# A change to a kernel

A Trainium2 kernel in raw Bass. Each change is traced through the code before it is run; then its result is given, and at the end why.

## The inputs

From the reference program:

~~~python
D_MODEL = 1024
BATCH = 1
SEQ = 512
DEPTH = 2
CHUNK = 64
Q_BLOCK = 128
N_A_LAYERS = DEPTH // 2
N_B_LAYERS = DEPTH - N_A_LAYERS
A_HEADS = 8
A_HEAD_DIM = D_MODEL // (2 * A_HEADS)
B_HEADS = 16
B_HEAD_DIM = D_MODEL // B_HEADS
LEFT_CHUNKS = 8
BAND_CHUNKS = LEFT_CHUNKS + 1
MAX_REL_DIST = 256
D_FF = -(-8 * D_MODEL // (3 * 256)) * 256
ROPE_THETA = 10000.0
LN_EPS = 1e-5
SUBLN_EPS = 1e-5
DEEPNORM_ALPHA = (2 * DEPTH) ** 0.25
DEEPNORM_BETA = (8 * DEPTH) ** -0.25
N_META = 16
EPS = 1e-6
HG_HEADS = 4
HG_DIM = 128
HG_WIDTH = HG_HEADS * HG_DIM
RET_HEADS = 4
RET_DK = 32
RET_DV = 64
RET_QK_WIDTH = RET_HEADS * RET_DK
RET_V_WIDTH = RET_HEADS * RET_DV
ROPE_BASE = 10000.0
LRU_WIDTH = 256
LRU_BLOCKS = 4
LRU_BLOCK = LRU_WIDTH // LRU_BLOCKS
LRU_CONV = 4
LRU_C = 8.0
D_MIX = HG_WIDTH + RET_V_WIDTH + LRU_WIDTH
IN_COLS = sum(IN_SIZES)
IN_SPLITS = tuple(int(s) for s in np.cumsum(IN_SIZES)[:-1])
D_FF_2 = 2816
FFN_CONV = 3
_drawn_inputs = setup_inputs
def setup_inputs(seed=0):
    out = dict(first_inputs(seed))
    for name, value in second_inputs(seed + 1).items():
        if name != "x":
            out[name + "_2"] = value
    return out
def setup_inputs(seed=0):
    import zlib
    import numpy as np
    out = dict(_drawn_inputs(seed))
    spreads = {}
    factors = {'a_subln_g': 4.776,
     'b_rel_bias': 4.545,
     'hg_lb_logits_2': 8.0,
     'hg_norm_g_2': 4.875,
     'ret_norm_g_2': 6.869,
     'lru_gate_a_b_2': 64.0,
     'lru_gate_i_b_2': 33.25,
     'norm_ffn_g_2': 2.955,
     'ffn_conv_b_2': 5.587,
     'final_norm_g_2': 8.014,
     'lru_conv_b_2': 5.985}
    for name, (base, spread) in spreads.items():
        noise = np.random.default_rng([zlib.crc32(name.encode()), seed]).standard_normal(out[name].shape)
        drawn = base * np.exp(spread * noise) if base else spread * noise
        out[name] = __import__('jax').numpy.asarray(drawn.astype(out[name].dtype))
    for name, factor in factors.items():
        out[name] = (out[name] * factor).astype(out[name].dtype)
    return out
~~~

## The kernel

This version passes the check below. Parts that the changes do not touch are left out, as marked.

~~~python
import math
from contextlib import ExitStack
import numpy as np
import concourse.bass as bass
from concourse import mybir
D = 1024
T = 528
META = 16
FF = 2816
NF = FF // 128
ALPHA = 4.0 ** 0.25
RAW = 3
NS = 3
NEG = -1.0e30
def unit_plan():
    plan = []
    def cols(name, c, nk=8, k0=0):
        plan.append((name, k0, nk, c, 128))
    def wide(name, c):
        plan.append((name, 0, 4, c, 256))
        plan.append((name, 4, 4, c, 256))
    def ffn(win, wout):
        for m in range(NF):
            cols(win, 128 * m)
            cols(win, FF + 128 * m)
        for m in range(8):
            for k0, nk in ((0, 8), (8, 8), (16, 6)):
                cols(wout, 128 * m, nk, k0)
# ... lines 29 to 62 left out
def param_columns():
    at, n = {}, 0
    for name, k in (("ln_g", 32), ("ln_b", 32), ("subln", 1), ("lam", 256), ("nmix", 16), ("nffn", 16),
                    ("nfin", 8), ("lb", 8), ("hgn", 2), ("retn", 2), ("lcw", 16), ("lcb", 4), ("gab", 4),
                    ("gib", 4), ("lru", 4), ("fcw", 264), ("fcb", 88)):
        at[name] = n
        n += k
    return at, n
CI, CM, CG, CB, CPA, CPR, CE = 0, 128, 256, 384, 512, 640, 768
CN = 772
class Tok:
    def __init__(self, eng):
        self.eng, self.used, self.sem, self.val = eng, False, None, 0
def flatten(w):
    if isinstance(w, (list, tuple)):
        for x in w:
            yield from flatten(x)
    elif w is not None:
        yield w
def do(method, *args, **named):
    return method, args, named
class Queue:
    def __init__(self, name):
        self.name, self.items = name, []
        self.last = None
    def __call__(self, what, *waits):
        flat = list(flatten(waits))
        for w in flat:
            w.used = True
        t = Tok(self.name)
        self.items.append((what, flat, t))
        self.last = t
        return t
def build(nc, wts, xT, mT, pp, cst, cstm, tA, tR, dt_h, biasT, gates, out):
    F = mybir.dt.float32
    R = mybir.dt.float32r
    U8 = mybir.dt.uint8
    ALU = mybir.AluOpType
    ACT = mybir.ActivationFunctionType
    AX = mybir.AxisListType
    plan = unit_plan()
    pc, npp = param_columns()
    pe, act, dve, pool, sp = (Queue(n) for n in ("pe", "act", "dve", "pool", "sp"))
    ctx = ExitStack()
    with ctx:
        def sb(name, shape, dt=F, c=ctx):
            return c.enter_context(nc.sbuf_tensor(name, shape, dt))
        X = sb("X", [128, 8, T])
        XH = sb("XH", [128, 8, T], R)
        XL = sb("XL", [128, 8, T], R)
        raw = sb("raw", [128, RAW, 2048])
        WH = sb("WH", [128, NS, 1024], R)
        WL = sb("WL", [128, NS, 1024], R)
        PP = sb("PP", [128, npp])
        C = sb("C", [128, CN])
        rstd = sb("rstd", [128, T])
        small = sb("small", [128, 64])
        P = ctx.enter_context(nc.psum_tensor("P", [128, 4096], F))
        sems = {n: ctx.enter_context(nc.semaphore("s_" + n)) for n in ("pe", "act", "dve", "pool")}
        raw_sem = [ctx.enter_context(nc.semaphore(f"s_raw{i}")) for i in range(RAW)]
        out_sem = ctx.enter_context(nc.semaphore("s_out"))
        nload = [0]
        issue = {"sp": nc.sync.dma_start, "act": nc.scalar.dma_start, "pool": nc.gpsimd.dma_start}
        def load(queue, dst, src, *waits):
            s = ctx.enter_context(nc.semaphore(f"s_ld{nload[0]}"))
            nload[0] += 1
            t = queue(do(issue[queue.name], dst, src), *waits)
            t.used, t.sem, t.val = False, s, 16
            return t
# ... lines 132 to 135 left out
        perm_a = C[:, CPA:CPA + 128]
        perm_r = C[:, CPR:CPR + 128]
        mask_uv = sb("mask_uv", [1, 192], mybir.dt.bfloat16)
        mask_u = mask_uv[:, 0:128]
        mask_v = mask_uv[:, 128:192]
        eps5 = C[:, CE:CE + 1]
        eps6 = C[:, CE + 1:CE + 2]
        def par(name, i, n=1):
            return PP[:, pc[name] + i:pc[name] + i + n]
        ld_x = [load(act, X[:, k, META:T], xT[:, k, :]) for k in range(8)]
        ld_c = load(pool, C[:, :], cst)
        ld_p = load(pool, PP[:, :], pp)
# ... lines 148 to 152 left out
        def one(b):
            return P[:, 512 * b:512 * b + 512], [(512 * b, META, T)], [b]
        def two(p):
            a = 1024 * p + 248
            return P[:, a:a + T], [(a, 0, 264), (a + 264, 264, T)], [2 * p, 2 * p + 1]
        def take(banks):
            w = [t for b in banks for t in bank_free[b]]
            return w
        def release(banks, *toks):
            for b in banks:
                bank_free[b] = list(toks)
# ... lines 164 to 167 left out
        st = {"conv": 0, "cur": -1, "load": 0, "share": False}
        def length(u):
            return plan[u][2] * plan[u][4]
        def load_chunks(upto):
            while st["load"] <= upto and 2 * st["load"] < len(plan):
                c = st["load"]
                n = length(2 * c) + length(2 * c + 1)
                s = c % RAW
                t = sp(do(nc.sync.dma_start, raw[:, s, 0:n], wts[c, :, 0:n]),
                       raw_done.get(c - RAW))
                t.sem, t.val = raw_sem[s], 16 * (c // RAW + 1)
                raw_tok[c] = t
                st["load"] += 1
        def convert(u):
# ... lines 182 to 189 left out
            else:
                tl = dve(do(nc.vector.tensor_tensor, WL[:, s, 0:n], src, WH[:, s, 0:n].bitcast(F), ALU.subtract), th)
            conv[u] = [th, tl]
            raw_done.setdefault(c, []).append(tl)
        def need(u):
            while st["conv"] <= u:
                convert(st["conv"])
                st["conv"] += 1
        def run_ahead():
            while st["conv"] < min(len(plan), st["cur"] + NS):
                convert(st["conv"])
                st["conv"] += 1
        background = []
        def step():
            if background:
                g = background.pop(0)
                try:
                    next(g)
                    background.append(g)
                except StopIteration:
                    pass
        def drain():
            while background:
                step()
        pace = {"rate": 0.6, "due": 0.0}
        def tick(w=1.0):
            pace["due"] = min(pace["due"] + w * pace["rate"], 3.0)
            while pace["due"] >= 1.0:
                pace["due"] -= 1.0
                step()
        def product(units, xh, xl, xready, region, lo_col=0):
            ap, segs, banks = region
            w0 = take(banks)
            kt = 0
            total = sum(plan[u][2] for u in units)
            for u in units:
                need(u)
                s = u % NS
                wt = conv[u]
                for k in range(plan[u][2]):
                    for i, (wb, xb) in enumerate(((WL, xh), (WH, xl), (WH, xh))):
                        for a, c0, c1 in segs:
                            first = kt == 0 and i == 0
                            lastm = kt == total - 1 and i == 2
                            t = pe(do(nc.tensor.matmul, P[:, a:a + c1 - c0], wb[:, s, 128 * k:128 * k + 128],
                                            xb[:, kt, c0 - lo_col:c1 - lo_col], start=first, stop=lastm),
                                   w0, wt, xready[kt])
                            w0, wt = None, None
                    kt += 1
                    tick()
                pe_done[u] = t
                st["cur"] = u
                run_ahead()
            return t
# ... lines 244 to 280 left out
        def units(n):
            u = unit[0]
            unit[0] += n
            return list(range(u, u + n))
        def ones_sum(m, src, region, first, last, waits, lo_col=0):
            ap, segs, banks = region
            for a, c0, c1 in segs:
                t = pe(do(nc.tensor.matmul, P[:, a:a + c1 - c0], m, src[:, c0 - lo_col:c1 - lo_col],
                                                             start=first, stop=last), waits)
            return t
        def inv_root(dst, src, eps, waits):
            a = act(do(nc.scalar.activation, dst, src, ACT.Ln, bias=eps), waits)
            return a, act(do(nc.scalar.activation, dst, dst, ACT.Exp, scale=-0.5), a)
        def split(src, h, l, waits, hw):
            th = act(do(nc.scalar.activation, h, src, ACT.Copy), waits, hw)
            tl = dve(do(nc.vector.tensor_tensor, l, src, h.bitcast(F), ALU.subtract), th, waits, hw)
            return th, tl
        tmp = [sb(f"tmp{i}", [128, T]) for i in range(4)]
        tmp_free = [[] for _ in range(4)]
        tmp_at = [0]
        def temp():
            i = tmp_at[0] % 4
            tmp_at[0] += 1
            return i, tmp[i], tmp_free[i]
        C1 = slice(META, T)
        xr = [None] * 8
        x_done = [[ld_x, ld_m, ld_c, ld_p]] * 8
        need(0)
        for k in range(8):
            th, tl = split(X[:, k, C1], XH[:, k, C1], XL[:, k, C1], [ld_x[k]], None)
            xr[k] = [th, tl]
            if k in (1, 3):
                need((k + 1) // 2)
        def residual_ln(l, j, tiles):
            g0 = pc["ln_g"] + 16 * l + 8 * j
            b0 = pc["ln_b"] + 16 * l + 8 * j
            mean = one(6)
            var = one(7)
            evac, last = [], None
            pend = []
            def sum_tile(m):
                w = [evac[m], ld_c] + (take(mean[2]) if m == 0 else [])
                return ones_sum(ones_mean, X[:, m, :], mean, m == 0, m == 7, w)
            for m in range(8):
                r = one(m % 3)
                t = tiles(m, r)
                v = dve(do(nc.vector.scalar_tensor_tensor, X[:, m, C1], X[:, m, C1], float(ALPHA), r[0],
                                                                   ALU.mult, ALU.add), t, x_done[m])
                release(r[2], v)
                evac.append(v)
                if m >= 1:
                    tm = sum_tile(m - 1)
            tm = sum_tile(7)
            wv = take(var[2])
            cen = []
            for m in range(8):
                c = dve(do(nc.vector.tensor_tensor, X[:, m, C1], X[:, m, C1], mean[0], ALU.subtract), tm, evac[m])
                cen.append(c)
                i, q, fr = temp()
                s = act(do(nc.scalar.activation, q[:, C1], X[:, m, C1], ACT.Square), c, fr)
                tv = ones_sum(ones_mean, q, var, m == 0, m == 7, [s] + wv)
                wv = []
                tmp_free[i] = [tv]
            release(mean[2], cen[-1])
            tl_, te = inv_root(rstd[:, C1], var[0], eps5, [tv, ld_c, rstd_free])
            release(var[2], tl_)
            dn = []
            for m in range(8):
                i, q, fr = temp()
                a = dve(do(nc.vector.tensor_tensor, q[:, C1], X[:, m, C1], rstd[:, C1], ALU.mult), te, cen[m], fr)
                h = act(do(nc.scalar.activation, XH[:, m, C1], q[:, C1], ACT.Identity, bias=PP[:, b0 + m:b0 + m + 1],
                                                         scale=PP[:, g0 + m:g0 + m + 1]), a, x_read)
                f = act(do(nc.scalar.activation, X[:, m, C1], q[:, C1], ACT.Identity, bias=PP[:, b0 + m:b0 + m + 1],
                                                         scale=PP[:, g0 + m:g0 + m + 1]), a)
                d = dve(do(nc.vector.tensor_tensor, XL[:, m, C1], X[:, m, C1], XH[:, m, C1].bitcast(F), ALU.subtract), f, h, x_read)
                tmp_free[i] = [f]
                x_done[m] = [f, d, h]
                xr[m] = [h, d]
            rstd_free[:] = [a]
        rstd_free = []
        x_read = []
        def phase_fence():
            return [q.last for q in (pe, act, dve)]
        ph = ExitStack()
        QT = [sb(f"QT{i}", [128, 2, 512], F, ph) for i in range(2)]
        KT = [sb(f"KT{i}", [128, 2, 512], F, ph) for i in range(2)]
        VN = [sb(f"VN{i}", [128, 4, 256], F, ph) for i in range(2)]
        OH = sb("OH", [128, 8, 512], R, ph)
        OL = sb("OL", [128, 8, 512], R, ph)
# ... lines 370 to 372 left out
        aTs = [sb(f"aT{i}", [128, 4, 512], F, ph) for i in range(2)]
        ld_t = load(pool, cosA[:, :, :], tA)
        lv = PP[:, pc["lam"]:pc["lam"] + 256]
        t0 = dve(do(nc.vector.tensor_tensor, qraw[0][:, 0:64], lv[:, 0:64], lv[:, 64:128], ALU.mult), ld_p)
        t1 = dve(do(nc.vector.tensor_tensor, qraw[0][:, 64:128], lv[:, 128:192], lv[:, 192:256], ALU.mult), ld_p)
        t2 = dve(do(nc.vector.tensor_reduce, small[:, 0:2], qraw[0][:, 0:128].rearrange("p (a b) -> p a b", a=2), AX.X, ALU.add), t0, t1)
        t3 = act(do(nc.scalar.activation, small[:, 0:2], small[:, 0:2], ACT.Exp), t2)
        t4 = dve(do(nc.vector.tensor_tensor, small[:, 2:3], small[:, 1:2], small[:, 0:1], ALU.subtract), t3)
        lam_init = 0.8 - 0.6 * math.exp(0.0)
        neglam = dve(do(nc.vector.tensor_scalar, small[:, 2:3], small[:, 2:3], -lam_init, None, ALU.add), t4)
        g8 = dve(do(nc.vector.tensor_scalar, small[:, 3:4], par("subln", 0), 1.0 - lam_init, None, ALU.mult), ld_p)
        qraw_free = [[t2], []]
        nrope = [0]
        def rope_tile(region, t, dst, dst_free, scale, table, perm, C0, prm_region):
            i = nrope[0] % 2
            nrope[0] += 1
            q = qraw[i]
            n = C0[1] - C0[0]
            a = act(do(nc.scalar.activation, q[:, 0:n], region[0], ACT.Copy, scale=scale), t, qraw_free[i])
            release(region[2], a)
            t_sw = ones_sum(perm, q, prm_region, True, True, [a] + take(prm_region[2]) + [ld_c], C0[0])
            j, w, fr = temp()
            b = dve(do(nc.vector.tensor_tensor, w[:, 0:n], q[:, 0:n], table[:, 0, :], ALU.mult), a, fr, ld_t)
            c = dve(do(nc.vector.tensor_tensor, dst, prm_region[0], table[:, 1, :], ALU.mult), t_sw, dst_free, ld_t)
            release(prm_region[2], c)
            d = dve(do(nc.vector.tensor_tensor, dst, dst, w[:, 0:n], ALU.add), b, c)
            tmp_free[j] = [d]
            qraw_free[i] = [b, t_sw]
            return d
        qk_free = [[], []]
        v_free = [[], []]
        pr_free = [[], []]
        aT_free = [[], []]
        o_ready = [None] * 8
        nat = [(META + 128 * i, META + 128 * i + 128) for i in range(4)]
        def nat_region(n):
            b = 7 if n // 2 == 0 else 6
            return P[:, 512 * b + 256 * (n % 2):512 * b + 256 * (n % 2) + 256], [b]
        def transposes(i, src, aT, bank, waits, afree):
            w = take([bank]) + waits
            for j in range(i + 1):
                t = pe(do(nc.tensor.transpose, P[:, 512 * bank + 128 * j:512 * bank + 128 * j + 128],
                                                  src[:, 128 * j:128 * j + 128], ident), w)
            v = act(do(nc.scalar.activation, aT[:, 0:i + 1, 128 * i:128 * i + 128],
                                           P[:, 512 * bank:512 * bank + 128 * (i + 1)].rearrange("p (j c) -> p j c", c=128),
                                           ACT.Copy), t, afree)
            release([bank], v)
            return t, v
        def attn_a(h, g, lane, qk_ready, v_ready):
            b0 = 2 + 2 * lane
            Q, K, V = QT[g % 2], KT[g % 2], VN[g % 2]
            hh = h % 2
# ... lines 425 to 466 left out
            t_ms = pe(do(nc.tensor.matmul, P[:, 512 * b0:512 * b0 + 512], ones_head, q[:, 0:512], start=True, stop=True),
                      s, take([b0]))
            yield
            a, b = inv_root(q[:, 0:512], P[:, 512 * b0:512 * b0 + 512], eps5, [t_ms])
            release([b0], a)
            n = dve(do(nc.vector.scalar_tensor_tensor, q[:, 0:512], P[:, o:o + 512], small[:, 3:4], q[:, 0:512],
                                                     ALU.mult, ALU.mult), b, g8)
            release([b0 + 1], n)
            th, tl = split(q[:, 0:512], OH[:, h, :], OL[:, h, :], [n], None)
            tmp_free[i1] = [th, tl]
            o_ready[h] = [th, tl]
        att_last = [None, None]
        pace["rate"] = 0.7
        for g in range(4):
            ready = []
            early = products(units(3), XH, XL, xr, [one(0), one(1), one(2)]) if g == 0 else []
            for part, dst in ((0, QT), (1, KT)):
                for j in range(2):
                    n = 2 * part + j
                    if early and n < 3:
                        r, t = one(n), early[n]
                    else:
                        r = one(n % 2)
                        t = product(units(1), XH, XL, xr, r)
                    ready.append(rope_tile(r, t, dst[g % 2][:, j, :], qk_free[g % 2], 0.125 if part == 0 else 1.0,
                                           cosA, perm_a, (META, T), one(6)))
            vt = []
            def keep_v(n, o, t, g=g, vt=vt):
                v = act(do(nc.scalar.activation, VN[g % 2][:, n, :], o, ACT.Copy), t, v_free[g % 2])
                vt.append(v)
                return [v]
            u = units(2)
            wide_product(u[0], nat, nat_region, keep_v, xr)
            drain()
            qk_free[(g + 1) % 2] = [x for x in att_last if x]
# ... lines 502 to 504 left out
        drain()
        x_read[:] = [pe_done[unit[0] - 1]]
        residual_ln(0, 0, lambda m, r: product(units(1), OH, OL, o_ready, r, lo_col=META))
        ph.close()
        def swiglu(l):
            ph = ExitStack()
            fence = phase_fence()
            HH = sb(f"HH{l}", [128, NF, 512], R, ph)
            HL = sb(f"HL{l}", [128, NF, 512], R, ph)
            hr = []
            early = products(units(3), XH, XL, xr, [one(0), one(1), one(2)])
            def tile(n):
                r = one(n % 4)
                return r, early[n] if n < 3 else product(units(1), XH, XL, xr, r)
# ... lines 519 to 533 left out
        ph = ExitStack()
        fence = phase_fence()
        QB = [sb(f"QB{i}", [128, 2, 512], F, ph) for i in range(2)]
        KB_ = [sb(f"KB{i}", [128, 2, 512], F, ph) for i in range(2)]
        VB = [sb(f"VB{i}", [128, 4, 256], F, ph) for i in range(2)]
# ... lines 539 to 552 left out
        def attn_b(tile, g, lane, qk_ready, v_ready):
            b0 = 2 + 2 * lane
            Q, K, V = QB[g % 2], KB_[g % 2], VB[g % 2]
# ... lines 556 to 619 left out
            def keep_vb(n, o, t, g=g, vt=vt):
                v = act(do(nc.scalar.activation, VB[g % 2][:, n, :], o, ACT.Copy), t, v_free[g % 2])
                vt.append(v)
                return [v]
# ... lines 624 to 630 left out
        drain()
        x_read[:] = [pe_done[unit[0] - 1]]
        residual_ln(1, 0, lambda m, r: product(units(1), OH2, OL2, o_ready, r, lo_col=META))
        ph.close()
        swiglu(1)
        squares = {}
        def add_square(m):
            i, q, fr = temp()
            squares[m] = (i, q, act(do(nc.scalar.activation, q[:, :], X[:, m, :], ACT.Square), x_done[m], fr))
        def sum_square(m):
            i, q, s = squares.pop(m)
            ms = two(3)
            t = ones_sum(ones_mean, q, ms, m == 0, m == 7, [s, ld_c] + (take(ms[2]) if m == 0 else []))
            tmp_free[i] = [t]
            squares["all"] = t
        def rms(g0, final=False):
            ms = two(3)
            a, b = inv_root(rstd[:, :], ms[0], eps6, [squares.pop("all"), rstd_free])
            release(ms[2], a)
            for m in range(8):
                i, q, fr = temp()
                n = dve(do(nc.vector.scalar_tensor_tensor, q[:, :], X[:, m, :], PP[:, g0 + m:g0 + m + 1], rstd[:, :],
                           ALU.mult, ALU.mult), b, fr, x_done[m])
                if final:
                    tok = load(sp, out[:, m, :], q[:, C1], n)
                    outs.append(tok)
                    tmp_free[i] = [tok]
                else:
                    th, tl = split(q[:, :], XH[:, m, :], XL[:, m, :], [n], x_read)
                    tmp_free[i] = [th, tl]
                    xr[m] = [th, tl]
            rstd_free[:] = [n]
        def residual(tiles, pairs):
            for m in range(8):
                r = two(m % pairs)
                t = tiles(m, r)
                v = dve(do(nc.vector.tensor_tensor, X[:, m, :], X[:, m, :], r[0], ALU.add), t, x_done[m])
                release(r[2], v)
                x_done[m] = [v]
                if m:
                    sum_square(m - 1)
                add_square(m)
            sum_square(7)
        outs = []
        nat5 = [(0, META)] + nat
        def mixer(l):
            ph = ExitStack()
            fence = phase_fence()
            GH = sb(f"GH{l}", [128, 8, T], R, ph)
            GL = sb(f"GL{l}", [128, 8, T], R, ph)
            VI = sb(f"VI{l}", [128, 5, 512], F, ph)
            VR = sb(f"VR{l}", [128, 5, 256], F, ph)
            maskw = sb(f"masks{l}", [128, 256], mybir.dt.int32, ph)
            masks = maskw[:, :].bitcast(U8).rearrange("p (l c) -> p l c", l=8)
            SC = sb(f"SC{l}", [128, 2560], F, ph)
            SM = sb(f"SM{l}", [16, T], F, ph)
            A, B, K, Q0, G, QA, KB = (sb(f"{n}{l}", [128, T], F, ph) for n in ("hA", "hB", "hK", "hQ", "hG", "hQA", "hKB"))
            Qs = (Q0, rstd)
            G2 = sb(f"hG2{l}", [128, T], F, ph)
            tab = sb(f"tab{l}", [128, 2, T], F, ph)
            dec = [sb(f"dec{l}{i}", [128, T], F, ph) for i in range(2)]
            gw = sb(f"gw{l}", [128, 4, 128], F, ph)
            lbv = sb(f"lbv{l}", [128, 32], F, ph)
            LX = sb(f"LX{l}", [128, 2, T + 3], F, ph)
            ld_mask = load(pool, maskw[:, :], cstm, fence)
            ld_tab = load(pool, tab[:, :, :], tR, fence)
            ld_gw = load(pool, gw[:, :, :], gates[l, :, :, :], fence)
            first = {}
            def fr(name):
                if name in first:
                    return first[name]
                return fence
            if l == 0:
                z0 = dve(do(nc.vector.memset, lbv[:, 0:4], 0.0), fence)
                z1 = dve(do(nc.vector.memset, lbv[:, 4:8], 1.0), fence)
                lb_ready = [z0, z1]
            else:
                l0, l1 = par("lb", 0, 4), par("lb", 4, 4)
                z0 = dve(do(nc.vector.tensor_tensor, lbv[:, 8:12], l0, l1, ALU.max), fence)
                z1 = dve(do(nc.vector.tensor_tensor, lbv[:, 12:16], l0, lbv[:, 8:12], ALU.subtract), z0)
                z2 = dve(do(nc.vector.tensor_tensor, lbv[:, 16:20], l1, lbv[:, 8:12], ALU.subtract), z0)
                z3 = act(do(nc.scalar.activation, lbv[:, 12:20], lbv[:, 12:20], ACT.Exp), z1, z2)
                z4 = dve(do(nc.vector.tensor_tensor, lbv[:, 20:24], lbv[:, 12:16], lbv[:, 16:20], ALU.add), z3)
                z5 = dve(do(nc.vector.reciprocal, lbv[:, 20:24], lbv[:, 20:24]), z4)
                z6 = dve(do(nc.vector.tensor_tensor, lbv[:, 0:4], lbv[:, 16:20], lbv[:, 20:24], ALU.mult), z5)
                z7 = dve(do(nc.vector.tensor_tensor, lbv[:, 4:8], lbv[:, 12:16], lbv[:, 20:24], ALU.mult), z5)
                lb_ready = [z6, z7]
            lam = par("lru", 2 * l, 2)
            a0 = dve(do(nc.vector.tensor_scalar, lbv[:, 24:26], lam, -1.0, 0.0, ALU.mult, ALU.max), fence, ld_p)
            a1 = dve(do(nc.vector.tensor_scalar, lbv[:, 26:28], lam, -1.0, None, ALU.mult), fence, ld_p)
            a2 = dve(do(nc.vector.tensor_tensor, lbv[:, 26:28], lbv[:, 26:28], lam, ALU.min), a1)
            a3 = act(do(nc.scalar.activation, lbv[:, 26:28], lbv[:, 26:28], ACT.Exp), a2)
            a4 = dve(do(nc.vector.tensor_scalar, lbv[:, 28:30], lbv[:, 26:28], 2.0, None, ALU.add), a3)
            a5 = dve(do(nc.vector.reciprocal, lbv[:, 28:30], lbv[:, 28:30]), a4)
            a6 = dve(do(nc.vector.tensor_tensor, lbv[:, 26:28], lbv[:, 26:28], lbv[:, 28:30], ALU.mult), a5)
            a7 = dve(do(nc.vector.tensor_tensor, lbv[:, 28:30], lbv[:, 26:28], lbv[:, 26:28], ALU.mult), a6)
            t = dve(do(nc.vector.tensor_scalar, lbv[:, 30:32], lbv[:, 28:30], 1.0 / 17, 1.0 / 15, ALU.mult, ALU.add), a7)
            for n in (13, 11, 9, 7, 5, 3, 1):
                t = dve(do(nc.vector.tensor_tensor, lbv[:, 30:32], lbv[:, 30:32], lbv[:, 28:30], ALU.mult), t)
                t = dve(do(nc.vector.tensor_scalar, lbv[:, 30:32], lbv[:, 30:32], 1.0 / n, None, ALU.add), t)
            t = dve(do(nc.vector.tensor_tensor, lbv[:, 30:32], lbv[:, 30:32], lbv[:, 26:28], ALU.mult), t)
            t = dve(do(nc.vector.tensor_scalar, lbv[:, 30:32], lbv[:, 30:32], 2.0, None, ALU.mult), t)
            t = dve(do(nc.vector.tensor_tensor, lbv[:, 30:32], lbv[:, 30:32], lbv[:, 24:26], ALU.add), t)
            a8 = dve(do(nc.vector.tensor_scalar, lbv[:, 24:26], lbv[:, 30:32], 8.0, None, ALU.mult), t)
            sp_ready = dve(do(nc.vector.tensor_scalar, lbv[:, 26:28], lbv[:, 24:26], -1.0, None, ALU.mult), a8)
            sc_zero = dve(do(nc.vector.memset, SC[:, :], 0.0), fence)
            sm_zero = dve(do(nc.vector.memset, SM[:, :], 0.0), fence)
            lx_zero = dve(do(nc.vector.memset, LX[:, :, 0:3], 0.0), fence)
            first["SC"] = [sc_zero]
            first["SM"] = [sm_zero]
            rot = [0]
            st["share"] = True
            pace["rate"] = 0.65
            def region():
                rot[0] += 1
                return two(rot[0] % 2)
            vi_ready, vr_ready = [], []
            def nat5_region(n):
                b = 2 * (n % 2) + (n // 2) % 2
                return P[0:(16 if n == 0 else 128), 512 * b:512 * b + 256], [b]
            def keep(dst, c0, lst):
                def f(n, o, t):
                    k = 16 if n == 0 else 128
                    v = act(do(nc.scalar.activation, dst[0:k, n, c0:c0 + 256], o, ACT.Copy), t, fence)
                    lst.append(v)
                    return [v]
                return f
            def out_split(src, k, waits, ti):
                th, tl = split(src, GH[:, k, :], GL[:, k, :], waits, fence)
                if ti is not None:
                    tmp_free[ti] = [th, tl]
                g_ready[k] = [th, tl]
                return [th, tl]
            g_ready = [None] * 8
            def segments(c0, c1):
                return [(a, b) for a, b in ((c0, min(c1, 264)), (max(c0, 264), c1)) if a < b]
            def level(src, sz, c0, c1):
                return src[:, c0:c1].rearrange("p (n h s) -> p n h s", h=2, s=sz)
            QAs, KBs = (QA, dec[0]), (KB, dec[1])
            qb_free = [fence, fence]
            def hgrn(h, toks):
                zA, zK, zQ, zG = toks
                Q = Qs[h % 2]
# ... lines 774 to 892 left out
            def last_of(name):
                return first.get(name, fence)
            for h in range(4):
                early = products(units(3), XH, XL, xr, [two(0), two(1), two(2)]) if h == 0 else []
                def tile(n):
                    r = two(n) if early else region()
                    return r, early[n] if early else product(units(1), XH, XL, xr, r)
# ... lines 900 to 932 left out
            def ret_gate(n):
                r = region()
                t = product(units(1), XH, XL, xr, r)
                v = act(do(nc.scalar.activation, (G, G2)[n][:, :], r[0], ACT.Silu), t, first[f"G{n}"])
                release(r[2], v)
                gr.append(v)
            ret_gate(0)
            drain()
            LY = (QA, KB)
            LR = [K, Q0, rstd]
            def lru():
                lrf = [first["K"], first["Q0"], first["Q1"]]
                for n in range(2):
                    Y = LR[0]
                    x = LX[:, n, :]
                    def cw(j, n=n):
                        return PP[:, pc["lcw"] + 8 * l + 2 * j + n:pc["lcw"] + 8 * l + 2 * j + n + 1]
# ... lines 950 to 963 left out
                    th = act(do(nc.scalar.activation, q[:, :], LR[1][:, :], ACT.Tanh, scale=lbv[:, 24 + n:25 + n]), s1, f1, sp_ready)
                    ea = act(do(nc.scalar.activation, LR[1][:, :], LR[1][:, :], ACT.Exp, scale=lbv[:, 26 + n:27 + n]), th, sp_ready)
                    ix = dve(do(nc.vector.tensor_tensor, Y[:, :], Y[:, :], LR[2][:, :], ALU.mult), s2, t)
                    a2 = dve(do(nc.vector.tensor_tensor, LR[2][:, :], LR[1][:, :], LR[1][:, :], ALU.mult), ea, ix)
                    a3 = dve(do(nc.vector.scalar_tensor_tensor, q[:, :], LR[2][:, :], 1.0, q[:, :], ALU.add, ALU.mult), a2, th)
                    a4 = act(do(nc.scalar.activation, q[:, :], q[:, :], ACT.Sqrt), a3)
                    a5 = dve(do(nc.vector.tensor_tensor, Y[:, :], Y[:, :], q[:, :], ALU.mult), a4, ix)
                    a6 = dve(do(nc.vector.tensor_tensor_scan, q[:, :], LR[1][:, :], Y[:, :], 0.0, ALU.mult, ALU.add), a5, ea)
                    a7 = dve(do(nc.vector.tensor_tensor, q[:, :], q[:, :], LY[n][:, :], ALU.mult), a6, ly_t[n])
                    o = out_split(q[:, :], 6 + n, [a7], i)
                    lrf = [[a5, a6], [a6], [a3]]
                    lr_end[:] = [a5, a6, a7]
                    yield
            lr_end = []
            dec_free = []
            QR, KR = A, B
            rr = []
            for n, (dst, name) in enumerate(((QR, "A"), (KR, "B"))):
                r = region()
                t = product(units(1), XH, XL, xr, r)
                qx = dec[n]
                a = act(do(nc.scalar.activation, qx[:, :], r[0], ACT.Copy), t, qb_free)
                release(r[2], a)
                pr_ = two(2)
                ts = ones_sum(perm_r, qx, pr_, True, True, [a] + take(pr_[2]))
                i, w_, f1 = temp()
                b = dve(do(nc.vector.tensor_tensor, w_[:, :], qx[:, :], tab[:, 0, :], ALU.mult), a, f1, ld_tab)
                c = dve(do(nc.vector.tensor_tensor, dst[:, :], pr_[0], tab[:, 1, :], ALU.mult), ts, first[name], ld_tab)
                release(pr_[2], c)
                d = dve(do(nc.vector.tensor_tensor, dst[:, :], dst[:, :], w_[:, :], ALU.add), b, c)
                tmp_free[i] = [d]
                rr.append(d)
                dec_free.append([b, ts])
            def retention():
                dfree = list(dec_free)
                for n in range(2):
                    reg = two(3)
                    wo = take(reg[2])
                    o = 1024 * 3 + 248
                    for half in range(2):
                        hh = 2 * n + half
                        dc = dec[half]
                        ld_d = load(pool, dc[:, :], dt_h[hh, :, :], dfree[half])
                        tl_ = []
                        r2 = two(2)
                        w = take(r2[2]) + rr
                        for a, b in segments(0, T):
                            t = pe(do(nc.tensor.matmul, P[0:16, 1024 * 2 + 248 + a:1024 * 2 + 248 + b], KR[32 * hh:32 * hh + 32, 0:16],
                                QR[32 * hh:32 * hh + 32, a:b], start=True, stop=True), w)
                        v = dve(do(nc.vector.tensor_tensor, SM[:, :], P[0:16, 2296:2296 + T], dc[0:16, :], ALU.mult),
                                t, ld_d, first["SM"])
                        release(r2[2], v)
                        tl_.append(v)
# ... lines 1017 to 1021 left out
                            v = dve(do(nc.vector.tensor_tensor, SC[:, 640 * j:640 * j + m], P[:, 512 * bk:512 * bk + m], dc[:, 0:m], ALU.mult), t, first["SC"])
# ... lines 1023 to 1074 left out
        def conv_glu(l):
            ph = ExitStack()
            fence = phase_fence()
            HH = sb(f"GHH{l}", [128, NF, T], R, ph)
            HL = sb(f"GHL{l}", [128, NF, T], R, ph)
            hr = []
            def conv_tile(r, t, c):
                def w(j):
                    k = pc["fcw"] + 132 * l + 44 * j + c
                    return PP[:, k:k + 1]
                i, y, f_ = temp()
                p = r[0]
                a = act(do(nc.scalar.activation, y[:, :], p, ACT.Identity, bias=par("fcb", 44 * l + c), scale=w(2)), t, f_)
                b = dve(do(nc.vector.scalar_tensor_tensor, y[:, 1:T], p[:, 0:T - 1], w(1), y[:, 1:T], ALU.mult, ALU.add), a)
                b = dve(do(nc.vector.scalar_tensor_tensor, y[:, 2:T], p[:, 0:T - 2], w(0), y[:, 2:T], ALU.mult, ALU.add), b)
                release(r[2], b)
                return i, y, b
            early = products(units(3), XH, XL, xr, [two(0), two(1), two(2)])
            def tile(n):
                r = two(n % 4)
                return r, early[n] if n < 3 else product(units(1), XH, XL, xr, r)
# ... lines 1096 to 1109 left out
        x_done = [x + [ld_m, ld_x] for x in x_done]
# ... lines 1111 to 1127 left out
        def emit(q, e):
            seen = {}
            mine = sems.get(q.name)
            for what, waits, t in q.items:
# ... lines 1132 to 1143 left out
                if t.sem is not None:
                    ins.then_inc(t.sem, 1 if t.sem is mine else 16)
        block = ctx.enter_context(nc.Block())
        @block.sync
        def _(e):
            emit(sp, e)
        @block.gpsimd
        def _(e):
            emit(pool, e)
        @block.scalar
        def _(e):
            emit(act, e)
        @block.vector
        def _(e):
            emit(dve, e)
        @block.tensor
        def _(e):
            emit(pe, e)
# ... lines 1162 to 1194 left out
def pack_weights(w):
    plan = unit_plan()
    out = np.zeros((len(plan) // 2, 128, 2048), np.float32)
    for c in range(len(plan) // 2):
        a = 0
        for name, k0, nk, c0, n in plan[2 * c:2 * c + 2]:
            blk = w[name][128 * k0:128 * (k0 + nk), c0:c0 + n].reshape(nk, 128, n).transpose(1, 0, 2)
            out[c, :, a:a + nk * n] = blk.reshape(128, nk * n)
            a += nk * n
    return out
# ... lines 1205 to 1207 left out
    def put(name, a):
        out[:, at[name]:at[name] + a.shape[1]] = a
    def tiles(a):
        return a.reshape(-1, 128).T
# ... lines 1212 to 1218 left out
    put("lb", tiles(p["hg_lb_logits_2"]))
# ... lines 1220 to 1225 left out
    put("lru", tiles(p["lru_lambda_2"]))
# ... lines 1227 to 1229 left out
def kernel(**inputs):
# ... lines 1231 to 1256 left out
    args = [nc.dram_tensor("in_" + k, a.shape, mybir.dt.from_np(a.dtype), kind="ExternalInput").ap()
            for k, a in arrays.items()]
    args.append(nc.dram_tensor("out_0", (128, 8, 512), mybir.dt.float32, kind="ExternalOutput").ap())
# ... lines 1260 to 1264 left out
~~~

## The check

Each version is built for the chip and then run in the instruction-level simulator with its race detector on. The run must end, and the outputs must be finite and agree with the reference within bounds. A version can fail by a data race, a semaphore race, a deadlock, NaN or inf, wrong values, a read of memory that it has not written, or a refusal by the build. The simulator fills memory that was never written with NaN and refuses most reads of bytes that still belong to an earlier tile. The race detector takes semaphore waits and drains, with what follows from them, as order. Queue order serves between TensorE's matmuls and transposes, except in the row-tile case below; on another engine it does not order a compute instruction's write after an earlier compute instruction's read, whatever the distance. It also counts as data races, when nothing orders them, two engines on one PSUM bank and 32-partition quadrant, reads included; two matmuls from different row tiles of one tiling mode into one bank and quadrant; and two Pool instructions in which different Q7 cores both read or both write the same 16 partitions, the cores being counted from each operand's start partition. A wait on an engine's compute instruction covers its earlier compute instructions. Most reads of SBUF or PSUM bytes last written under another tensor's name are refused, padding included.

## Change 1, to the kernel above

~~~diff
--- before.py
+++ after.py
@@ -117,6 +117,7 @@
         C = sb("C", [128, CN])
         rstd = sb("rstd", [128, T])
         small = sb("small", [128, 64])
+        lbvs = [sb(f"lbv{l}", [128, 32]) for l in range(2)]
         P = ctx.enter_context(nc.psum_tensor("P", [128, 4096], F))
         sems = {n: ctx.enter_context(nc.semaphore("s_" + n)) for n in ("pe", "act", "dve", "pool")}
         raw_sem = [ctx.enter_context(nc.semaphore(f"s_raw{i}")) for i in range(RAW)]
@@ -211,8 +212,11 @@
         def drain():
             while background:
                 step()
+        soon = []
         pace = {"rate": 0.6, "due": 0.0}
         def tick(w=1.0):
+            while soon:
+                soon.pop(0)()
             pace["due"] = min(pace["due"] + w * pace["rate"], 3.0)
             while pace["due"] >= 1.0:
                 pace["due"] -= 1.0
@@ -311,13 +315,16 @@
             xr[k] = [th, tl]
             if k in (1, 3):
                 need((k + 1) // 2)
+        def ln_exp_tables():
+            act(do(nc.scalar.preload_act_table_set, "natural_log_exp_and_others"))
         def residual_ln(l, j, tiles):
             g0 = pc["ln_g"] + 16 * l + 8 * j
             b0 = pc["ln_b"] + 16 * l + 8 * j
             mean = one(6)
             var = one(7)
-            evac, last = [], None
-            pend = []
+            evac = []
+            feeds = not (l == 1 and j == 1)
+            ln_exp_tables()
             def sum_tile(m):
                 w = [evac[m], ld_c] + (take(mean[2]) if m == 0 else [])
                 return ones_sum(ones_mean, X[:, m, :], mean, m == 0, m == 7, w)
@@ -342,20 +349,24 @@
                 wv = []
                 tmp_free[i] = [tv]
             release(mean[2], cen[-1])
+            need(st["cur"] + NS)
             tl_, te = inv_root(rstd[:, C1], var[0], eps5, [tv, ld_c, rstd_free])
             release(var[2], tl_)
             dn = []
             for m in range(8):
                 i, q, fr = temp()
                 a = dve(do(nc.vector.tensor_tensor, q[:, C1], X[:, m, C1], rstd[:, C1], ALU.mult), te, cen[m], fr)
-                h = act(do(nc.scalar.activation, XH[:, m, C1], q[:, C1], ACT.Identity, bias=PP[:, b0 + m:b0 + m + 1],
-                                                         scale=PP[:, g0 + m:g0 + m + 1]), a, x_read)
+                h = feeds and act(do(nc.scalar.activation, XH[:, m, C1], q[:, C1], ACT.Identity,
+                                     bias=PP[:, b0 + m:b0 + m + 1], scale=PP[:, g0 + m:g0 + m + 1]), a, x_read)
                 f = act(do(nc.scalar.activation, X[:, m, C1], q[:, C1], ACT.Identity, bias=PP[:, b0 + m:b0 + m + 1],
                                                          scale=PP[:, g0 + m:g0 + m + 1]), a)
-                d = dve(do(nc.vector.tensor_tensor, XL[:, m, C1], X[:, m, C1], XH[:, m, C1].bitcast(F), ALU.subtract), f, h, x_read)
                 tmp_free[i] = [f]
-                x_done[m] = [f, d, h]
-                xr[m] = [h, d]
+                x_done[m] = [f]
+                if feeds:
+                    d = dve(do(nc.vector.tensor_tensor, XL[:, m, C1], X[:, m, C1], XH[:, m, C1].bitcast(F), ALU.subtract),
+                            f, h, x_read)
+                    x_done[m] = [f, d, h]
+                    xr[m] = [h, d]
             rstd_free[:] = [a]
         rstd_free = []
         x_read = []
@@ -390,6 +401,12 @@
             n = C0[1] - C0[0]
             a = act(do(nc.scalar.activation, q[:, 0:n], region[0], ACT.Copy, scale=scale), t, qraw_free[i])
             release(region[2], a)
+            out = []
+            def rest():
+                out.append(rope_rest(region, i, q, n, a, dst, dst_free, table, perm, C0, prm_region))
+            soon.append(rest)
+            return out
+        def rope_rest(region, i, q, n, a, dst, dst_free, table, perm, C0, prm_region):
             t_sw = ones_sum(perm, q, prm_region, True, True, [a] + take(prm_region[2]) + [ld_c], C0[0])
             j, w, fr = temp()
             b = dve(do(nc.vector.tensor_tensor, w[:, 0:n], q[:, 0:n], table[:, 0, :], ALU.mult), a, fr, ld_t)
@@ -399,6 +416,43 @@
             tmp_free[j] = [d]
             qraw_free[i] = [b, t_sw]
             return d
+        layer_const = []
+        def decays(l):
+            lbv = lbvs[l]
+            if l == 0:
+                z0 = dve(do(nc.vector.memset, lbv[:, 0:4], 0.0), ld_p)
+                z1 = dve(do(nc.vector.memset, lbv[:, 4:8], 1.0), ld_p)
+                lb_ready = [z0, z1]
+            else:
+                l0, l1 = par("lb", 0, 4), par("lb", 4, 4)
+                z0 = dve(do(nc.vector.tensor_tensor, lbv[:, 8:12], l0, l1, ALU.max), ld_p)
+                z1 = dve(do(nc.vector.tensor_tensor, lbv[:, 12:16], l0, lbv[:, 8:12], ALU.subtract), z0)
+                z2 = dve(do(nc.vector.tensor_tensor, lbv[:, 16:20], l1, lbv[:, 8:12], ALU.subtract), z0)
+                z3 = act(do(nc.scalar.activation, lbv[:, 12:20], lbv[:, 12:20], ACT.Exp), z1, z2)
+                z4 = dve(do(nc.vector.tensor_tensor, lbv[:, 20:24], lbv[:, 12:16], lbv[:, 16:20], ALU.add), z3)
+                z5 = dve(do(nc.vector.reciprocal, lbv[:, 20:24], lbv[:, 20:24]), z4)
+                z6 = dve(do(nc.vector.tensor_tensor, lbv[:, 0:4], lbv[:, 16:20], lbv[:, 20:24], ALU.mult), z5)
+                z7 = dve(do(nc.vector.tensor_tensor, lbv[:, 4:8], lbv[:, 12:16], lbv[:, 20:24], ALU.mult), z5)
+                lb_ready = [z6, z7]
+            lam = par("lru", 2 * l, 2)
+            a0 = dve(do(nc.vector.tensor_scalar, lbv[:, 24:26], lam, -1.0, 0.0, ALU.mult, ALU.max), ld_p)
+            a1 = dve(do(nc.vector.tensor_scalar, lbv[:, 26:28], lam, -1.0, None, ALU.mult), ld_p)
+            a2 = dve(do(nc.vector.tensor_tensor, lbv[:, 26:28], lbv[:, 26:28], lam, ALU.min), a1)
+            a3 = act(do(nc.scalar.activation, lbv[:, 26:28], lbv[:, 26:28], ACT.Exp), a2)
+            a4 = dve(do(nc.vector.tensor_scalar, lbv[:, 28:30], lbv[:, 26:28], 2.0, None, ALU.add), a3)
+            a5 = dve(do(nc.vector.reciprocal, lbv[:, 28:30], lbv[:, 28:30]), a4)
+            a6 = dve(do(nc.vector.tensor_tensor, lbv[:, 26:28], lbv[:, 26:28], lbv[:, 28:30], ALU.mult), a5)
+            a7 = dve(do(nc.vector.tensor_tensor, lbv[:, 28:30], lbv[:, 26:28], lbv[:, 26:28], ALU.mult), a6)
+            t = dve(do(nc.vector.tensor_scalar, lbv[:, 30:32], lbv[:, 28:30], 1.0 / 17, 1.0 / 15, ALU.mult, ALU.add), a7)
+            for n in (13, 11, 9, 7, 5, 3, 1):
+                t = dve(do(nc.vector.tensor_tensor, lbv[:, 30:32], lbv[:, 30:32], lbv[:, 28:30], ALU.mult), t)
+                t = dve(do(nc.vector.tensor_scalar, lbv[:, 30:32], lbv[:, 30:32], 1.0 / n, None, ALU.add), t)
+            t = dve(do(nc.vector.tensor_tensor, lbv[:, 30:32], lbv[:, 30:32], lbv[:, 26:28], ALU.mult), t)
+            t = dve(do(nc.vector.tensor_scalar, lbv[:, 30:32], lbv[:, 30:32], 2.0, None, ALU.mult), t)
+            t = dve(do(nc.vector.tensor_tensor, lbv[:, 30:32], lbv[:, 30:32], lbv[:, 24:26], ALU.add), t)
+            a8 = dve(do(nc.vector.tensor_scalar, lbv[:, 24:26], lbv[:, 30:32], 8.0, None, ALU.mult), t)
+            sp_ready = dve(do(nc.vector.tensor_scalar, lbv[:, 26:28], lbv[:, 24:26], -1.0, None, ALU.mult), a8)
+            layer_const.append((lb_ready, sp_ready))
         qk_free = [[], []]
         v_free = [[], []]
         pr_free = [[], []]
@@ -488,6 +542,9 @@
                     else:
                         r = one(n % 2)
                         t = product(units(1), XH, XL, xr, r)
+                    if g == 0 and n == 3:
+                        decays(0)
+                        decays(1)
                     ready.append(rope_tile(r, t, dst[g % 2][:, j, :], qk_free[g % 2], 0.125 if part == 0 else 1.0,
                                            cosA, perm_a, (META, T), one(6)))
             vt = []
@@ -645,6 +702,8 @@
             squares["all"] = t
         def rms(g0, final=False):
             ms = two(3)
+            if not final:
+                need(st["cur"] + NS)
             a, b = inv_root(rstd[:, :], ms[0], eps6, [squares.pop("all"), rstd_free])
             release(ms[2], a)
             for m in range(8):
@@ -661,6 +720,7 @@
                     xr[m] = [th, tl]
             rstd_free[:] = [n]
         def residual(tiles, pairs):
+            ln_exp_tables()
             for m in range(8):
                 r = two(m % pairs)
                 t = tiles(m, r)
@@ -690,7 +750,6 @@
             tab = sb(f"tab{l}", [128, 2, T], F, ph)
             dec = [sb(f"dec{l}{i}", [128, T], F, ph) for i in range(2)]
             gw = sb(f"gw{l}", [128, 4, 128], F, ph)
-            lbv = sb(f"lbv{l}", [128, 32], F, ph)
             LX = sb(f"LX{l}", [128, 2, T + 3], F, ph)
             ld_mask = load(pool, maskw[:, :], cstm, fence)
             ld_tab = load(pool, tab[:, :, :], tR, fence)
@@ -700,42 +759,11 @@
                 if name in first:
                     return first[name]
                 return fence
-            if l == 0:
-                z0 = dve(do(nc.vector.memset, lbv[:, 0:4], 0.0), fence)
-                z1 = dve(do(nc.vector.memset, lbv[:, 4:8], 1.0), fence)
-                lb_ready = [z0, z1]
-            else:
-                l0, l1 = par("lb", 0, 4), par("lb", 4, 4)
-                z0 = dve(do(nc.vector.tensor_tensor, lbv[:, 8:12], l0, l1, ALU.max), fence)
-                z1 = dve(do(nc.vector.tensor_tensor, lbv[:, 12:16], l0, lbv[:, 8:12], ALU.subtract), z0)
-                z2 = dve(do(nc.vector.tensor_tensor, lbv[:, 16:20], l1, lbv[:, 8:12], ALU.subtract), z0)
-                z3 = act(do(nc.scalar.activation, lbv[:, 12:20], lbv[:, 12:20], ACT.Exp), z1, z2)
-                z4 = dve(do(nc.vector.tensor_tensor, lbv[:, 20:24], lbv[:, 12:16], lbv[:, 16:20], ALU.add), z3)
-                z5 = dve(do(nc.vector.reciprocal, lbv[:, 20:24], lbv[:, 20:24]), z4)
-                z6 = dve(do(nc.vector.tensor_tensor, lbv[:, 0:4], lbv[:, 16:20], lbv[:, 20:24], ALU.mult), z5)
-                z7 = dve(do(nc.vector.tensor_tensor, lbv[:, 4:8], lbv[:, 12:16], lbv[:, 20:24], ALU.mult), z5)
-                lb_ready = [z6, z7]
-            lam = par("lru", 2 * l, 2)
-            a0 = dve(do(nc.vector.tensor_scalar, lbv[:, 24:26], lam, -1.0, 0.0, ALU.mult, ALU.max), fence, ld_p)
-            a1 = dve(do(nc.vector.tensor_scalar, lbv[:, 26:28], lam, -1.0, None, ALU.mult), fence, ld_p)
-            a2 = dve(do(nc.vector.tensor_tensor, lbv[:, 26:28], lbv[:, 26:28], lam, ALU.min), a1)
-            a3 = act(do(nc.scalar.activation, lbv[:, 26:28], lbv[:, 26:28], ACT.Exp), a2)
-            a4 = dve(do(nc.vector.tensor_scalar, lbv[:, 28:30], lbv[:, 26:28], 2.0, None, ALU.add), a3)
-            a5 = dve(do(nc.vector.reciprocal, lbv[:, 28:30], lbv[:, 28:30]), a4)
-            a6 = dve(do(nc.vector.tensor_tensor, lbv[:, 26:28], lbv[:, 26:28], lbv[:, 28:30], ALU.mult), a5)
-            a7 = dve(do(nc.vector.tensor_tensor, lbv[:, 28:30], lbv[:, 26:28], lbv[:, 26:28], ALU.mult), a6)
-            t = dve(do(nc.vector.tensor_scalar, lbv[:, 30:32], lbv[:, 28:30], 1.0 / 17, 1.0 / 15, ALU.mult, ALU.add), a7)
-            for n in (13, 11, 9, 7, 5, 3, 1):
-                t = dve(do(nc.vector.tensor_tensor, lbv[:, 30:32], lbv[:, 30:32], lbv[:, 28:30], ALU.mult), t)
-                t = dve(do(nc.vector.tensor_scalar, lbv[:, 30:32], lbv[:, 30:32], 1.0 / n, None, ALU.add), t)
-            t = dve(do(nc.vector.tensor_tensor, lbv[:, 30:32], lbv[:, 30:32], lbv[:, 26:28], ALU.mult), t)
-            t = dve(do(nc.vector.tensor_scalar, lbv[:, 30:32], lbv[:, 30:32], 2.0, None, ALU.mult), t)
-            t = dve(do(nc.vector.tensor_tensor, lbv[:, 30:32], lbv[:, 30:32], lbv[:, 24:26], ALU.add), t)
-            a8 = dve(do(nc.vector.tensor_scalar, lbv[:, 24:26], lbv[:, 30:32], 8.0, None, ALU.mult), t)
-            sp_ready = dve(do(nc.vector.tensor_scalar, lbv[:, 26:28], lbv[:, 24:26], -1.0, None, ALU.mult), a8)
-            sc_zero = dve(do(nc.vector.memset, SC[:, :], 0.0), fence)
-            sm_zero = dve(do(nc.vector.memset, SM[:, :], 0.0), fence)
-            lx_zero = dve(do(nc.vector.memset, LX[:, :, 0:3], 0.0), fence)
+            lb_ready, sp_ready = layer_const[l]
+            lbv = lbvs[l]
+            sc_zero = pool(do(nc.gpsimd.memset, SC[:, :], 0.0), fence)
+            sm_zero = pool(do(nc.gpsimd.memset, SM[:, :], 0.0), fence)
+            lx_zero = pool(do(nc.gpsimd.memset, LX[:, :, 0:3], 0.0), fence)
             first["SC"] = [sc_zero]
             first["SM"] = [sm_zero]
             rot = [0]
@@ -984,17 +1012,21 @@
                 qx = dec[n]
                 a = act(do(nc.scalar.activation, qx[:, :], r[0], ACT.Copy), t, qb_free)
                 release(r[2], a)
-                pr_ = two(2)
-                ts = ones_sum(perm_r, qx, pr_, True, True, [a] + take(pr_[2]))
-                i, w_, f1 = temp()
-                b = dve(do(nc.vector.tensor_tensor, w_[:, :], qx[:, :], tab[:, 0, :], ALU.mult), a, f1, ld_tab)
-                c = dve(do(nc.vector.tensor_tensor, dst[:, :], pr_[0], tab[:, 1, :], ALU.mult), ts, first[name], ld_tab)
-                release(pr_[2], c)
-                d = dve(do(nc.vector.tensor_tensor, dst[:, :], dst[:, :], w_[:, :], ALU.add), b, c)
-                tmp_free[i] = [d]
-                rr.append(d)
-                dec_free.append([b, ts])
+                def rest(qx=qx, a=a, dst=dst, name=name):
+                    pr_ = two(2)
+                    ts = ones_sum(perm_r, qx, pr_, True, True, [a] + take(pr_[2]))
+                    i, w_, f1 = temp()
+                    b = dve(do(nc.vector.tensor_tensor, w_[:, :], qx[:, :], tab[:, 0, :], ALU.mult), a, f1, ld_tab)
+                    c = dve(do(nc.vector.tensor_tensor, dst[:, :], pr_[0], tab[:, 1, :], ALU.mult), ts, first[name], ld_tab)
+                    release(pr_[2], c)
+                    d = dve(do(nc.vector.tensor_tensor, dst[:, :], dst[:, :], w_[:, :], ALU.add), b, c)
+                    tmp_free[i] = [d]
+                    rr.append(d)
+                    dec_free.append([b, ts])
+                soon.append(rest)
             def retention():
+                while len(dec_free) < 2:
+                    yield
                 dfree = list(dec_free)
                 for n in range(2):
                     reg = two(3)
~~~

### Trace

1. The diff in order.
 - `lbvs`: two persistent [128, 32] tiles, 256 B per partition; `lbv{l}` leaves the mixer.
 - `soon`: a list of closures, run at the start of `tick`.
 - `ln_exp_tables`: an ACT table preload, in `residual_ln` and `residual`.
 - `residual_ln`: `need(st["cur"] + NS)` before `inv_root`; `feeds` drops the XH/XL writes for l=1, j=1.
 - `rope_tile`: the ACT copy into `qraw[i]` stays; the PE permutation (bank 6), the DVE work, `tmp_free` and `qraw_free` move to `rope_rest`, deferred through `soon`.
 - `decays`: the lbv chain, issued at g=0, n=3.
 - `rms`: the same `need`, unless final.
 - mixer: lbv from `lbvs`; the SC, SM and LX memsets move to Pool.
 - mixer QR/KR: the permutation deferred (banks 4, 5, `dec[n]`); `retention` yields until `dec_free` has two entries.

2. `lbvs` and `decays`. Every read column is written first: 26:28 by a1, 28:30 by a4, 30:32 by the first `t`, 8:24 by z0..z7 for l=1. The removed `fence` waits guarded reuse of phase memory; these tiles are in the outer context, so only `ld_p` is needed, and the chain starters carry it. The final add reads 24:26 from a0, which precedes waited DVE tokens. For l=0 the z part writes only 0:8, as before. Closed by the chain itself.

3. `need(st["cur"] + NS)`. With NS = 3, unit cur+3 takes slot cur % 3, and `pe_done[cur]` is set at the end of `product`, before this call. Does `need` overrun the plan, having no `min(len(plan), ...)`? `residual_ln` and a non-final `rms` are followed by mixer or conv units, and the final one is guarded. How `convert` waits on the slot is left out. No fault in the printed lines.

4. `feeds`. With l=1, j=1, `h` is False and used nowhere, since `d` and the longer `x_done` are under `if feeds`. `x_done[m] = [f]` is still a list. XH and XL are rewritten by the split in `rms` with `[n], x_read`; that sets a fresh `xr`. Earlier writes of XH were read by PE through `xr`, so `x_read` orders them transitively, provided its left-out assignment names the last reader.

5. The preload issues no access to a tile and its token is not waited on by name. Whether the builder has that method with that set name is not shown; the Trainium skill does name `natural_log_exp_and_others` as the set holding both exp and ln (ScalarE: Activation LUTs). No verdict rests on it.

6. `rope_tile`, the deferred half. Buffer choice: `i = nrope[0] % 2`, so two qraw buffers are in rotation, and `qraw_free` starts as `[[t2], []]`. The copy is `act(do(nc.scalar.activation, q[:, 0:n], region[0], ACT.Copy, scale=scale), t, qraw_free[i])`. Its protection is `qraw_free[i] = [b, t_sw]`, now set only inside `rope_rest`. Does the rest of tile n always run before tile n+2 takes the same buffer? Closures run only in `tick`; among printed lines only `product` calls it.

7. Middle trips first, g=1: each n calls `product` before `rope_tile`. At n=2 the buffer of n=0 is wanted; the rest of n=0 ran at the first tick of the product for n=1. `qraw_free` is then fresh. Fine for g = 1, 2, 3. The rest of n=3 needs a tick in `wide_product`, whose body is left out.

8. First trips, g=0. `early = products(units(3), ...)` runs before the loop, when `soon` is empty. Then:
 - n=0: `early and n < 3` holds, so no `product`. nrope 0, i=0. ACT copy a0 writes qraw[0], columns 0:512, waiting on early[0] and t2. soon = [rest0].
 - n=1: no `product`. i=1, copy a1 writes qraw[1]. soon = [rest0, rest1].
 - n=2: no `product`, so no tick. i = 2 % 2 = 0. Copy a2 writes qraw[0] and waits on early[2] and `qraw_free[0]`, which is still [t2]. soon = [rest0, rest1, rest2].
 - n=3: `product(units(1), ...)` into bank 1; its first `tick` runs all three closures.

9. What rest0 waits on. `ones_sum(perm, q, ...)` carries `[a] + take(...) + [ld_c]` with a = a0; DVE `b` carries a0, a temp list and `ld_t`. Could another wait cover a2? The PE stream before it, the n=3 product, waits on `take([1])`, which is a1 by `release(region[2], a)`, and on `conv` of unit 3. Unit 3 was issued by `run_ahead` with cur = 2 at the latest (units below 5), before a0 in the ACT queue. So PE has observed ACT only up to a1. a2 comes after a1, so nothing places it before or after the PE read of qraw[0]. In the other direction, a2 waits on early[2] and t2 only, both issued before rest0's reads. The accesses are unordered: an ACT write of qraw[0] against a PE read and a DVE read of the same 512 columns.

10. Could the program be saved by value? No: a0's data (Q tile 0) is replaced by tile 2 (a K tile, scale 1.0) if a2 lands first, and QT[0][:, 0] would be wrong. Either way the race comes earlier than any output comparison. Correcting the breadth of step 6: the fault needs three tiles without a tick, which only g=0 supplies.

11. `dst_free`, bank 6 and temps in the closures: `take(prm_region[2])` is evaluated at run time, so rest1 waits on the release by rest0's c. Three temps are drawn in sequence and released at once. Closed.

12. Mixer Pool memsets: SC, SM and LX all start at partition 0, so the same core serves the same 16 partitions; SBUF only, legal for Pool. `first["SC"]` and `first["SM"]` carry tokens that the printed DVE writes wait on. The use of `lx_zero` is left out.

13. Mixer `rest`: `qx=dec[n]` differs per n, defaults bind per trip, and each trip's product ticks the earlier closure. The second closure and the spin in `retention` depend on a later tick in left-out lines.

14. Forecast: the certain fault is in g=0, where a2 overwrites qraw[0] with rest0 still pending; it occurs on every schedule and early in the run. It should be reported as a data race between ScalarE's copy and the TensorE or VectorE read; wrong values would rank second.

Verdict before the run: it fails with a data race (chance of passing: 4 in 100).

### Result

The version failed with a data race.

~~~text
RaceCondition: Single-core race (core 0)
WRITE(qraw0) without proper synchronization with prior op WRITE(qraw0) which is Activation instruction #23, but this WRITE is only synchronized with Activation instructions through #19.
Prior Instruction I-715 : ACT Activation out=[dt.float32@qraw0_set:[[512, 128], [1, 512]]] in=[dt.float32@P_set:[[4096, 128], [1, 512]], 0, 0.125, 0] func=ActivationFunctionType.Copy  update:S[s_act]++1
Current Instruction I-718 : ACT Activation wait:S[s_pe]>=3 out=[dt.float32@qraw0_set:[[512, 128], [1, 512]]] in=[dt.float32@P_set+1024:[[4096, 128], [1, 512]], 0, 1, 0] func=ActivationFunctionType.Copy  update:S[s_act]++1
~~~

## Trying a fix

Step 8 found this. I-715 (Activation #23, scale 0.125) is a0; I-718 (P_set+1024, s_pe>=3) is a2, covered only through #19. The message pairs the two writes, not step 9's reads. The third rope_tile needs rest0's tokens, so flushing there cures it and keeps deferral.

~~~diff
--- before.py
+++ after.py
@@ -396,4 +396,6 @@
         nrope = [0]
         def rope_tile(region, t, dst, dst_free, scale, table, perm, C0, prm_region):
+            while len(soon) > 1:
+                soon.pop(0)()
             i = nrope[0] % 2
             nrope[0] += 1
~~~

At g=0, n=2 two closures are pending; rest0 runs, so a2 waits on its DVE and PE reads, each ordered after a0. At n=3 the product has emptied the list. Bank 6 and temps are taken in order. No space is added. The risk is elsewhere: rest3 during wide_product, the second mixer closure and the spin in retention rest on ticks in left-out lines, and the preload method is unproved. Chance of passing: 80 in 100.

The patched version passed the check.

The run confirms that flushing the oldest closure orders the two copies, under this check and not on a chip. For the check the patch cures the fault, and by the code it also puts the copy after the closure's PE and VectorE reads. It gives up one deferral: the permutation for n=0 is queued ahead of the n=3 product. The flush could also stand in the group loop, before the call for n=2. The forecast's doubts about ticks rest on left-out lines.

## Why change 1 failed

The rule comes from the check: it takes semaphore waits and drains, with what follows from them, as order, so queue order on ScalarE does not order two copies into one buffer. Before the change `rope_tile` set `qraw_free[i] = [b, t_sw]` before it returned. Both tokens depended on the earlier copy, so waiting on them ordered the two writes and also put the new copy after the buffer's reads. The change moved that assignment into a closure that only `tick` runs. At g=0 the tiles n=0, 1 and 2 come from `early` with no tick between them, so the copy for n=2 took the old `qraw_free[0]`, which held only t2.

On a chip. This kernel was not run on a chip.

The trace in hindsight. Step 8 decided it. The message reports the write after write of the two copies, not the pair that step 14 forecast; steps 9 and 14 name the copy against the later PE or VectorE reads, which the same missing wait leaves open, though no run shows them.

Step 4's claim that `x_read` orders the rewrite of XH rests on its own proviso: the printed `x_read[:] = [pe_done[unit[0] - 1]]` precedes only the j=0 calls, and any assignment for l=1, j=1 is in left-out lines.

Steps 3, 4, 5, 7, 12 and 13 leave doubts on left-out lines or the builder; the patched version passed with all of those lines in place, the preload call included, which settles them under this check. No run showed a second fault.

To carry over, for the check. When part of a routine that rotates buffers is deferred, check that the token list freeing a buffer is refreshed before that buffer's next use, and run the trip on which the event that drains the deferred work does not occur, here the precomputed `early` tiles.
